# Transformer step with forgetting attention, retention, gated merge and MLP

A Trainium2 kernel in raw Bass, and a series of changes to it. Each change is traced through the code, then its result is given.

The sync engine loads weight units, the scalar engine rounds each to a high part, the vector engine subtracts to get the low part, and the tensor engine multiplies into the two PSUM banks of `pd`. Sixteen projection strips are copied into the two halves of `rows`, and the GPSIMD queue stores each half to DRAM with three DMAs counted on `stored`. A loop over eight heads, two per trip, then runs softmax attention with cumulative forget terms, while `turn_read` drains the projections that retention and the gates use later. Retention, the gated merge, the output projection and the MLP follow. Each `arena` call lays its buffers over those of the call before it, so the semaphores order the reuse of bytes as well as the flow of data.

## The inputs

The reference program's inputs, by name, type and shape:

~~~text
x_prompt: float32 [1, 1024, 1024]
x_sample: float32 [1, 32, 1024]
state_ret: float32 [1, 1, 4, 128, 256]
cache_fox_k: float32 [1, 1, 512, 8, 128]
cache_fox_v: float32 [1, 1, 512, 8, 128]
cache_fox_logf: float32 [1, 1, 512, 8]
meta_tokens: float32 [16, 1024]
norm1_g: float32 [1, 1024]
w_in: float32 [1, 1024, 8200]
b_forget: float32 [1, 8]
q_norm_g: float32 [1, 128]
k_norm_g: float32 [1, 128]
ret_gn_g: float32 [1, 1024]
w_ret_out: float32 [1, 1024, 1024]
w_fox_out: float32 [1, 1024, 1024]
w_o: float32 [1, 1024, 1024]
norm2_g: float32 [1, 1024]
w_ff1: float32 [1, 1024, 4096]
w_ff2: float32 [1, 4096, 1024]
~~~

## The kernel

This version passes the check below. Parts that the changes do not touch are left out, as marked.

~~~python
from contextlib import ExitStack
import concourse.bass as bass
from concourse import mybir
F32 = mybir.dt.float32
F32R = mybir.dt.float32r
ALU = mybir.AluOpType
ACT = mybir.ActivationFunctionType
AX = mybir.AxisListType
P = 128
D = 1024
KC = D // P
SEQ = 1024
NT = SEQ // P
NS = 32
NM = 16
NPAST = 512
NC = NPAST // P
TOUT = SEQ + NS
TALL = TOUT + NM
TPAD = (NT + 1) * P
NQ = NT + 1
FH = 8
RH = 4
RV = 256
EPS = 1e-6
SCALE = float(P) ** -0.5
NEG = -1e30
W_RQ, W_RV, W_RG, W_FQ, W_FK, W_FV, W_FF, W_GA, W_GB = 0, 1024, 2048, 3072, 4096, 5120, 6144, 6152, 7176
UNIT = 1024
NB = 2
def hybrid_step(nc, x_prompt, x_sample, state_ret, cache_k, cache_v, cache_logf, meta, norm1_g, w_in,
# ... lines 32 to 35 left out
    def sb(name, shape, dt=F32, stack=ctx):
        return stack.enter_context(nc.sbuf_tensor(name, shape, dt))
    def sem(name):
        return ctx.enter_context(nc.semaphore(name))
    def wait(eng, s, value):
        if not isinstance(value, int) or value > 0:
            eng.wait_ge(s, value)
# ... lines 43 to 64 left out
    def dram(name, shape, dt=F32):
        return nc.dram_tensor(name, shape, dt, kind="Internal").ap()
    pq = dram("q_rows", (NM + SEQ, D))
    sq = dram("q_rows_sample", (NS, D))
    prv = dram("rv_rows", (NM + SEQ, D))
    srv = dram("rv_rows_sample", (NS, D))
    rot = dram("rotated", (8, P, TALL))
    gates = dram("gates", (3 * KC, P, TOUT))
    negc = dram("neg_cumsum", (2, FH, SEQ + NM + NPAST + NS), F32R)
    foxT = dram("fox_out_T", (KC, P, TOUT))
    retT = dram("ret_out_T", (KC, P, TOUT))
    hrow = dram("h_rows", (TOUT, D))
    xh = sb("act_hi", [P, KC, TPAD], F32R)
    xl = sb("act_lo", [P, KC, TPAD], F32R)
# ... lines 79 to 89 left out
    lsum = sb("row_sum", [P, 2])
    linv = sb("row_sum_inv", [P, 2])
    bfT = sb("b_forget_col", [FH, 1])
    def arena(sizes):
        with ExitStack() as s:
            return [sb(n, shape, dt, s) for n, shape, dt in sizes]
    xt, xn, g1, xsq = arena([("x_rows", [P, NQ, D], F32), ("xn_rows", [P, 2, D], F32), ("norm1_bc", [P, D], F32), ("x_squares", [P, 2, D], F32)])
    lfc, cosT, sinT, rows, gq, gk, cst, crow, lfr, nchl, junk, lf = arena([
        ("lf_tmp", [FH, 2, TALL], F32), ("cos", [P, TALL], F32), ("sin", [P, TALL], F32),
        ("strip_rows", [P, 2, NQ, 256], F32), ("gq_bc", [P, P], F32), ("gk_bc", [P, P], F32),
        ("cumsum", [FH, TALL + NPAST], F32), ("cache_lf_rows", [P, NC, FH], F32),
        ("logf_rows", [P, NQ, FH], F32), ("negc_hl", [FH, 2, SEQ + NM + NPAST + NS], F32R), ("row_squares", [P, 18, P], F32), ("logf_T", [FH, TALL], F32)])
    (stage, _, _, prob, fst, pT, kcT, rtmp, kT, qrow, qsrow, krow, kmrow, ksrow, kcrow, ncr, vrow, vmrow, vsrow, vcrow,
     qT) = arena([
        ("stage", [P, 2, TALL], F32), ("cos_kept", [P, TALL], F32), ("sin_kept", [P, TALL], F32),
        ("probs", [P, 2, SEQ + NM], F32), ("fox_stage", [P, TOUT], F32), ("probsT", [P, NT + 1, P], F32),
        ("fkcT", [P, NPAST], F32), ("rot_tmp", [P, 2, 2, 360], F32), ("fkT", [P, SEQ + NM + NS], F32),
        ("fq_rows", [P, NT, P], F32), ("fq_rows_s", [NS, P], F32), ("fk_rows", [P, NT, P], F32),
        ("fk_rows_m", [NM, P], F32), ("fk_rows_s", [NS, P], F32), ("fk_rows_c", [P, NC, P], F32),
        ("negc_rows", [P, SEQ + NM + NPAST + NS], F32R), ("fv_rows", [P, NT, P], F32), ("fv_rows_m", [NM, P], F32), ("fv_rows_s", [NS, P], F32),
        ("fv_rows_c", [P, NC, P], F32),
        ("fqT", [P, TOUT], F32)])
    (_, mT, state, sTd, kd, qg, rvrow, rvm, rvs, yraw, bns, rgT, _, s0s, rqT, rkT, dec) = arena([
        ("stage_kept", [P, 2, TALL], F32), ("merged_T", [P, KC, TOUT], F32), ("ret_state", [P, RV], F32),
        ("scores_T", [P, 2, P], F32), ("k_decayed", [P, 2, P], F32), ("q_decayed", [P, 2, P], F32),
        ("rv_rows_sb", [P, NT, RV], F32), ("rv_rows_m", [NM, RV], F32), ("rv_rows_s", [NS, RV], F32),
        ("y_raw", [P, NQ, RV], F32), ("bn_stats", [P, NQ, 8], F32), ("ret_gate_T", [P, 2, TOUT], F32),
        ("attention_end", [P, 312], F32), ("sample_state", [P, RV], F32), ("rqT", [P, TALL], F32),
        ("rkT", [P, TALL], F32), ("decay", [P, 264], F32)])
    _, _, _, araw0, _, mtmp, _, araw1 = arena([
        ("stage_kept2", [P, 2, TALL], F32), ("merged_T_kept", [P, KC, TOUT], F32), ("ret_state_kept", [P, RV], F32),
        ("ret_out_back0", [P, 3, TOUT], F32), ("x_again_kept", [P, 3008], F32), ("gated", [P, 2, 352], F32),
        ("kept", [P, 1504], F32), ("ret_out_back1", [P, 3, TOUT], F32)])
    hsb, hn, xrow, g2, hsq = arena([("h_sb", [P, NQ, D], F32), ("hn_rows", [P, 2, D], F32),
                               ("x_again", [P, 2, NQ, 256], F32), ("norm2_bc", [P, D], F32), ("h_squares", [P, 2, D], F32)])
    yT, hback, yout, uh, ul, relu, usq = arena([
        ("y_T", [P, KC, TOUT], F32), ("h_back", [P, 2, D], F32), ("y_rows", [P, 2, D], F32),
        ("u_hi", [P, 4, TOUT], F32R), ("u_lo", [P, 4, TOUT], F32R), ("relu", [P, 2, 352], F32), ("u", [P, 2, 352], F32)])
    pd = ctx.enter_context(nc.psum_tensor("ps_dense", [P, NB, 512], F32))
    pt = ctx.enter_context(nc.psum_tensor("ps_turn", [P, 2, 512], F32))
    ps = ctx.enter_context(nc.psum_tensor("ps_scores", [P, 3 * 512], F32))
    po = ctx.enter_context(nc.psum_tensor("ps_out", [P, 512], F32))
# ... lines 132 to 151 left out
        def __init__(self, first, step=0, i=None):
            self.first, self.step, self.i = first, step, i
        def __add__(self, k):
            return At(self.first + k, self.step, self.i)
        def __sub__(self, k):
            return self + (-k)
        def mod(self, m):
            assert self.i is None or self.step % m == 0
            return self.first % m
        def times(self, m, plus=0):
            return At(self.first * m + plus, self.step * m, self.i).v
        def over(self, m):
            assert self.i is None or self.step % m == 0
            return At(self.first // m, self.step // m, self.i)
        @property
        def v(self):
            return self.first if self.i is None else self.i * self.step + self.first
    STRIPS = 16
    U_STRIP, N_STRIP = 1, 3
    U_TURN, N_TURN = U_STRIP + 2 * STRIPS, N_STRIP + NQ * STRIPS
    U_GB, N_GB = U_TURN + 3 * FH, N_TURN + 9 * FH
    U_FOX, N_FOX = U_GB + 8, N_GB + 24
    U_RET, N_RET = U_FOX + 8, N_FOX + 24
    U_WO, N_WO = U_RET + 8, N_RET + 24
    U_MLP, N_MLP = U_WO + 8, N_WO + 4 * NQ
    G_N = 36
    U_END = U_MLP + 64
    A_NORM1 = 2 * NQ
    A_FOX, A_RET, A_M, A_NORM2 = A_NORM1 + 24, A_NORM1 + 48, A_NORM1 + 72, A_NORM1 + 72 + 2 * NQ
    ST_STRIP = 48
    ST_TURN = ST_STRIP * STRIPS
    ST_GB = ST_TURN + 64 * FH
    ST_RET = ST_GB + 16 * 8
    def ring(u):
        return 1 + (u.first - U_TURN) % 3 if U_TURN <= u.first < U_GB else u.mod(4)
    def load_unit(sp, u, src):
        wait(sp, w_lo_s, (u - 1).v)
        k = src.shape[1]
        sp.dma_start(raw[:, u.mod(2), :].rearrange("p (k m) -> p k m", k=k), src).then_inc(w_in_s[u.mod(2)], 16)
    def split_hi(act, u, n):
        act.wait_ge(w_in_s[u.mod(2)], At(u.first // 2, u.step // 2, u.i).times(16, 16))
        wait(act, mm_done, n.v)
        nc.scalar.copy(wh[:, ring(u), :], raw[:, u.mod(2), :]).then_inc(w_hi_s, 1)
    def split_lo(dve, u):
        dve.wait_ge(w_hi_s, (u + 1).v)
        nc.vector.tensor_tensor(wl[:, ring(u), :], raw[:, u.mod(2), :], wh[:, ring(u), :],
                                ALU.subtract).then_inc(w_lo_s, 1)
# ... lines 199 to 211 left out
    def turned_step(pe, n, us, c, w, **kw):
        turned_piece(pe, n, us, c, w, 0, parts=1, **kw)
# ... lines 214 to 223 left out
    def strip_src(w, c):
        return [w[:, 4 * j:4 * j + 4, c] for j in range(2)]
    def link(dve, ins, chain):
        ins.then_inc(dch, 1)
        chain[0] = chain[0] + 1
        dve.wait_ge(dch, chain[0].v)
    def root_start(dve, src, w, inv, chain):
        link(dve, nc.vector.tensor_scalar(stat[:, 1, 0:w], src, inv, EPS, ALU.mult, ALU.add), chain)
# ... lines 232 to 238 left out
    def turn_rows_pe(pe, rows_ap, i, a_base, norm_base):
        pe.wait_ge(v_norm, norm_base + i + 1)
        for g in range(2):
            wait(pe, a_lo, a_base + max(2 * i + g - 1, 0))
            for c in range(4):
                mm = nc.tensor.transpose(pt[:, g, c * P:c * P + P],
                                         rows_ap[:, i % 2, (4 * g + c) * P:(4 * g + c + 1) * P], ident[:])
            mm.then_inc(t_done[g], 1)
    def resplit_hi(j, src):
        c, w = O3[j]
        for k in range(KC):
            nc.scalar.copy(xh[:, k, c:c + w], src[k][:, c:c + w]).then_inc(a_hi, 1)
# ... lines 251 to 257 left out
    def third_of(i):
        return min(2, (P * (i + 1) - 1) // O3[0][1])
    def third_last(j):
        return (O3[j][0] + O3[j][1] - 1) // P
    LAST_TURNS = [[[], [], []], [[0], [1], []], [[2], [3], [4]]]
    m_rows = [mT[:, k, :] for k in range(KC)]
    ret_rows = [(araw0, araw1)[k // 3][:, k % 3, :] for k in range(6)] + [rgT[:, e, :] for e in range(2)]
    def act_cols(x, i, g):
        return x[:, 4 * g:4 * g + 4, i * P:i * P + P]
    def turn_rows_act(act, i, t_base):
        for g in range(2):
            act.wait_ge(t_done[g], t_base[g] + i + 1)
            nc.scalar.copy(act_cols(xh, i, g), pt[:, g, :].rearrange("p (c t) -> p c t", c=4)).then_inc(a_hi, 1)
    def turn_rows_dve(dve, i, h_base, l_base=None):
        for g in range(2):
            dve.wait_ge(a_hi, h_base + 2 * i + g + 1)
            nc.vector.tensor_tensor(act_cols(xl, i, g), pt[:, g, :].rearrange("p (c t) -> p c t", c=4),
                                    act_cols(xh, i, g), ALU.subtract).then_inc(a_lo, 1)
# ... lines 276 to 285 left out
    GROUPS = att_groups()
    PER_BANK = [sum(g[2] == b for g in GROUPS) for b in range(2)]
    T_ATT = [NQ + 1, NQ + 1]
    T_NORM2 = [T_ATT[b] + FH * PER_BANK[b] for b in range(2)]
    T_FIN = [T_NORM2[b] + NQ for b in range(2)]
    def nth(g):
        return sum(x[2] == GROUPS[g][2] for x in GROUPS[:g])
    def step_groups(j):
        return [g for g in range(len(GROUPS)) if GROUPS[g][0] == j]
    NKEY = SEQ + NM
# ... lines 296 to 307 left out
    def prob_block(j, b):
        if j == NT:
            return b * P, (P if b < NC else NS)
        return (0, NM) if b == NT else (NM + b * P, P)
# ... lines 312 to 332 left out
    ATT = FH * 9
    E0, O0 = 1, 1
    CH = [(TOUT, NM)] + [(i * P, P) for i in range(NT)] + [(SEQ, NS)]
    NCH = len(CH)
    D_GQ, D_COL = P, 2 * P
    C_KP, C_KM, C_KS, C_GP, C_GS = range(5)
    RT_GROUPS = [(e, [(e, 4 * z + x, P) for x in range(4)]) for e in range(2) for z in range(2)]
# ... lines 340 to 364 left out
    def _(sp):
        sp.dma_start(ident[:], c_ident).then_inc(const_in, 16)
        def load_xrows(i):
            sp.dma_start(xt[:, i, :], xp[i * P:(i + 1) * P, :]).then_inc(x_in[i], 16)
# ... lines 369 to 382 left out
        def strip_units(u, c):
            for j in range(2):
                load_unit(sp, u + j, win[:, 4 * j:4 * j + 4, c])
# ... lines 386 to 397 left out
        def load_qk(h):
            hc = bass.ds(h.times(P), P)
            for dst, src in ((qrow[:], pq[NM:, hc].rearrange("(i p) d -> p i d", p=P)), (qsrow[:], sq[:, hc]),
                             (krow[:], pk[NM:, hc].rearrange("(i p) d -> p i d", p=P)), (kmrow[:], pk[0:NM, hc]),
                             (ksrow[:], sk[:, hc]), (kcrow[:], ck[:, hc].rearrange("(i p) d -> p i d", p=P))):
                sp.dma_start(dst, src).then_inc(ld_qk, 16)
        def load_v(h):
# ... lines 405 to 408 left out
            row = negc[:, bass.ds(h.v, 1), :].rearrange("a b n -> a (b n)")
            sp.dma_start(ncr[0:2, :].bitcast(F32), row.bitcast(F32)).then_inc(ld_n, 16)
        def turn_unit(h, q):
            load_unit(sp, At(U_TURN + 3 * h.first + q, 3 * h.step, h.i),
                      win[:, :, bass.ds(h.times(P, (W_RQ, W_RG, W_GA)[q]), P)])
        sp.wait_ge(stored, 8 * ST_STRIP)
        sp.wait_ge(lf_st, 64)
        load_qk(At(0))
        turn_unit(At(0), 0)
        turn_unit(At(0), 1)
        sp.wait_ge(stored, 12 * ST_STRIP)
        sp.wait_ge(ncr_zero, 1)
        load_v(At(0))
# ... lines 422 to 434 left out
        def branch_unit(x):
            w, q = ((win, x), (wfo, x - 8), (wro, x - 16))[x // 8]
            c = q * P + (W_GB if w is win else 0)
            load_unit(sp, At(U_GB + x), w[:, :, c:c + P])
        def load_gate(x, kind):
            sp.wait_ge(bank_free, N_FOX + 3 * (x - 1))
            sp.dma_start(stage[:, x % 2, 0:TOUT], gates[3 * (x % 8) + kind]).then_inc(g_in[x % 2], 16)
        def load_ret_qk(r):
            for dst, src in ((rqT[:], rot[r]), (rkT[:], rot[RH + r]), (dec[:], c_decay[r])):
                sp.dma_start(dst, src).then_inc(ld_r, 16)
        def load_ret_v(r):
            c = slice(r * RV, r * RV + RV)
            for dst, src in ((rvrow[:], prv[NM:, c].rearrange("(i p) d -> p i d", p=P)), (rvm[:], prv[0:NM, c]),
                             (rvs[:], srv[:, c])):
                sp.dma_start(dst, src).then_inc(ld_rv, 16)
        def load_ret_gate(r):
            for dst, src in ((s0s[:], st_in[r]), (rgT[:, 0, :], gates[6 * r]), (rgT[:, 1, :], gates[6 * r + 3])):
                sp.dma_start(dst, src).then_inc(ld_s, 16)
        for x in range(2):
            branch_unit(x)
        sp.wait_ge(stored, ST_TURN + 64 * 7)
        load_ret_qk(0)
        sp.dma_start(gnT[:], ret_gn_g.rearrange("a (k p) -> p (a k)", p=P), allow_slow_non_contiguous=True).then_inc(ld_g, 16)
# ... lines 458 to 460 left out
        branch_unit(3)
        sp.wait_ge(stored, ST_GB)
        load_ret_gate(0)
        for r in range(RH):
# ... lines 465 to 468 left out
            if r == 2:
                sp.wait_ge(stored, ST_RET)
            if fox:
                load_gate(x - 7, 2)
# ... lines 473 to 489 left out
            if r == 1:
                sp.wait_ge(stored, ST_RET - 16)
            if fox or r == 1:
                load_gate(x - 4, 2 if r < 3 else 1)
# ... lines 494 to 497 left out
        def load_x(s):
            c = slice(256 * s, 256 * s + 256)
            sp.dma_start(xrow[:, s % 2, 0:NT, :], xp[:, c].rearrange("(i p) d -> p i d", p=P)).then_inc(x2_in[s % 2], 16)
            sp.dma_start(xrow[0:NS, s % 2, NT, :], xs[:, c]).then_inc(x2_in[s % 2], 16)
        def wo_units(s):
            for j in range(2):
                load_unit(sp, At(U_WO + 2 * s + j), wout[:, 4 * j:4 * j + 4, 256 * s:256 * s + 256])
        for q in range(5):
            branch_unit(19 + q)
# ... lines 507 to 527 left out
        def hload(i):
            n = P if i < NT else NS
            sp.dma_start(hback[0:n, i % 2, :], hrow[i * P:i * P + n, :]).then_inc(hb_in[i % 2], 16)
# ... lines 531 to 540 left out
        sp.wait_ge(lf_st, 64)
        sp.wait_ge(stored, ST_RET)
        sp.wait_ge(r_sto, RH * 64)
    @block.gpsimd
    def _(pool):
        nc.gpsimd.memset(xt[:, NT, :], 0.0).then_inc(pad_ok, 1)
        def store_strip(s, prompt, sample, c, normed, n=None):
            if normed:
                pool.wait_ge(strip_ok, (s + 1).v)
            else:
                pool.wait_ge(bank_free, (n + NQ).v)
            src = rows[:, s.mod(2)]
            pool.dma_start(prompt[NM:, c].rearrange("(i p) d -> p i d", p=P), src[:, 0:NT, :]).then_inc(stored, 16)
            pool.wait_ge(stored, s.times(ST_STRIP, 16))
            pool.dma_start(sample[:, c], src[0:NS, NT, :]).then_inc(stored, 16)
            pool.dma_start(prompt[0:NM, c], src[NS:NS + NM, NT, :]).then_inc(stored, 16)
            pool.wait_ge(stored, s.times(ST_STRIP, ST_STRIP))
        def store_logf():
            pool.wait_ge(nc_ok, 1)
            pool.dma_start(negc.rearrange("a h n -> h a n").bitcast(F32), nchl[:].bitcast(F32)).then_inc(lf_st, 16)
            pool.wait_ge(lf_r, 1)
            pool.dma_start(plf[NM:, :].rearrange("(i p) h -> p i h", p=P), lfr[:, 0:NT, :]).then_inc(lf_st, 16)
            pool.dma_start(slf, lfr[0:NS, NT, :]).then_inc(lf_st, 16)
            pool.dma_start(plf[0:NM, :], lfr[NS:NS + NM, NT, :]).then_inc(lf_st, 16)
            pool.wait_ge(lf_st, 64)
        store_logf()
        for s in range(4):
            store_strip(At(s), pq, sq, slice(256 * s, 256 * s + 256), True)
        for kind, (p_rows, s_rows) in ((1, (pk, sk)), (2, (pv, sv)), (3, (prv, srv))):
# ... lines 570 to 573 left out
            if kind == 1:
                nc.gpsimd.memset(ncr[:].bitcast(F32), 0.0).then_inc(ncr_zero, 1)
        def row_of(x, h, m=1, k=0):
            return x[bass.ds(h.times(m, k), 1)].rearrange("a p n -> (a p) n")
        with pool.Fori(0, FH // 2) as i:
            for b in range(2):
                h = At(b, 2, i)
                pool.wait_ge(unit_v, h.times(1, 1))
                pool.dma_start(row_of(rot, h), stage[:, b, :]).then_inc(stored, 16)
                pool.wait_ge(stored, h.times(64, ST_TURN + 16))
                pool.wait_ge(bank_free, h.times(9, N_TURN + 6))
                pool.dma_start(row_of(gates, h, 3, 0), stage[:, 1 - b, 0:TOUT]).then_inc(stored, 16)
                pool.wait_ge(stored, h.times(64, ST_TURN + 32))
                pool.wait_ge(o_read, h.times(9, O0 + 9))
                pool.dma_start(row_of(foxT, h), fst[:]).then_inc(stored, 16)
                pool.wait_ge(stored, h.times(64, ST_TURN + 48))
                pool.wait_ge(bank_free, h.times(9, N_TURN + 9))
                pool.dma_start(row_of(gates, h, 3, 1), stage[:, b, 0:TOUT]).then_inc(stored, 16)
                pool.wait_ge(stored, h.times(64, ST_TURN + 64))
        nc.gpsimd.memset(yraw[:, NT, :], 0.0)
        nc.gpsimd.memset(bns[:, NT, :], 1.0).then_inc(yz_ok, 1)
        def ret_head(r, gb):
            def store_gb(q):
                pool.wait_ge(bank_free, r.times(12, N_GB + 3 * q + 3))
                pool.dma_start(row_of(gates, r, 12, 3 * q + 2), stage[:, q % 2, 0:TOUT]).then_inc(stored, 16)
                pool.wait_ge(stored, r.times(64, ST_GB + 16 * q + 16))
            if gb:
                store_gb(0)
# ... lines 602 to 619 left out
        for s in range(4):
            c = slice(256 * s, 256 * s + 256)
            pool.wait_ge(bank_free, N_WO + NQ * (s + 1))
            pool.dma_start(hrow[0:SEQ, c].rearrange("(i p) d -> p i d", p=P), hsb[:, 0:NT, c]).then_inc(h_st, 16)
            pool.dma_start(hrow[SEQ:, c], hsb[0:NS, NT, c]).then_inc(h_st, 16)
            pool.wait_ge(h_st, 32 * (s + 1))
        pool.wait_ge(v_norm, 2 * NQ)
        nc.gpsimd.memset(yT[:], 0.0).then_inc(y_zero, 1)
    @block.tensor
    def _(pe):
        pe.wait_ge(const_in, 48)
        for j, (c, w) in enumerate(T3):
            for i in ((0, 1, 2, 3, 4), (5, 6, 7), (8,))[j]:
                turn_rows_pe(pe, xn, i, 0, 0)
            pe.wait_ge(a_lo, 6 * j + 6)
            pe.wait_ge(w_lo_s, 1)
            turned_step(pe, At(j), 0, c, w)
        def strip(u, n):
            pe.wait_ge(w_lo_s, (u + 2).v)
            for i in range(NQ):
                strip_step(pe, n + i, u, i)
        def logf_turns():
            pe.wait_ge(small_in, 80)
            for c in range(NC):
                mm = nc.tensor.transpose(pt[0:FH, 0, c * P:c * P + P], crow[:, c, :], ident[:])
# ... lines 645 to 659 left out
        def tgroup(h, g):
# ... lines 661 to 665 left out
            else:
                for x, b in enumerate(blocks):
                    c, k = prob_block(j, b)
                    m, o = (NS, P + (x - 1) * NS) if j == NT and x else (P, x * P)
                    mm = nc.tensor.transpose(pt[0:k, bank, o:o + m], prob[0:m, j % 2, c:c + k], ident[0:m, 0:m])
            mm.then_inc(t_done[bank], 1)
        def turned_before(h, g):
            for b in range(2):
                pe.wait_ge(t_read[b], h.times(PER_BANK[b], T_READ0[b] + sum(x[2] == b for x in GROUPS[:g])))
        def scores(h, j):
# ... lines 676 to 679 left out
            if j < NT:
                n = NM + P * (j + 1)
                for a in range(0, n, 512):
                    b = min(n, a + 512)
                    d0 = max(a, n - P)
                    nc.tensor.matmul(ps[:, a:b], qT[:, j * P:j * P + P], kT[:, a:b], start=True, stop=False)
                    mm = nc.tensor.matmul(ps[:, a:b], onesr[:], ncr[:, a:b], start=False, stop=(d0 >= b))
                    if d0 < b:
                        mm = nc.tensor.matmul(ps[:, d0:b], identr[:], maskr[:, d0 - n + P:b - n + P], start=False, stop=True)
            else:
                q, o1 = qT[:, SEQ:TOUT], onesr[:, 0:NS].bitcast(F32)
                nr = ncr[:].bitcast(F32)
                nc.tensor.matmul(ps[0:NS, 0:512], q, kcT[:], start=True, stop=False)
                nc.tensor.matmul(ps[0:NS, 0:512], o1, nr[:, NKEY:NKEY + NPAST], start=False, stop=True)
                nc.tensor.matmul(ps[0:NS, 512:512 + NS], q, kT[:, NKEY:NKEY + NS], start=True, stop=False)
                nc.tensor.matmul(ps[0:NS, 512:512 + NS], o1, nr[:, NKEY + NPAST:], start=False, stop=False)
                mm = nc.tensor.matmul(ps[0:NS, 512:512 + NS], ident[:, 0:NS], maskr[:, 0:NS].bitcast(F32), start=False, stop=True)
            mm.then_inc(s_done, 1)
        def turn_probs(h, j):
            pe.wait_ge(p_done, h.times(9, j + 1))
            for g in step_groups(j)[:2]:
                tgroup(h, g)
        def weigh(h, j):
# ... lines 703 to 711 left out
            if j == NT:
                parts = [(b, vcrow[:, b, :], pT[:, b, 0:w]) for b in range(NC)] + [(NC, vsrow[:], pT[0:NS, NC, 0:w])]
            else:
                parts = [(b, vrow[:, b, :], pT[:, b, 0:w]) for b in range(j + 1)] + [(NT, vmrow[:], pT[0:NM, NT, 0:w])]
            for x, (b, v, p) in enumerate(parts):
                if b not in early and parts[x - 1][0] in early:
# ... lines 718 to 747 left out
        def ret_a(r, c):
            c0, m = CH[c]
            if c:
                pe.wait_ge(r_ad, r.times(NCH, c))
                nc.tensor.matmul(ps[0:m, 0:m], rkT[:, c0:c0 + m], rqT[:, c0:c0 + m], start=True, stop=True)
            nc.tensor.transpose(pt[0:m, 0, 0:P], rkT[:, c0:c0 + m], ident[:]).then_inc(r_a, 1)
# ... lines 754 to 826 left out
        def ff2(g, q, m, j, step):
            c, w = O3[j]
            turned_step(pe, At(N_MLP + G_N * g.first + 12 + step, G_N * g.step, g.i), (U_MLP + q) % 4, c, w,
                        hi=uh, lo=ul, kc=4, m0=m * P)
# ... lines 831 to 862 left out
    def _(act):
        def square1(i):
            act.wait_ge(x_in[i], 16 if i < NT else 32)
            wait(act, a_ssq, i - 1)
            nc.scalar.activation(xsq[:, i % 2, :], xt[:, i, :], ACT.Square, accum_out=stat[:, 0, i:i + 1]).then_inc(a_ssq, 1)
        def root1(b):
            act.wait_ge(ms_ok, b + 1)
            nc.scalar.activation(stat[:, 2, 3 * b:3 * b + 3], stat[:, 1, 3 * b:3 * b + 3], ACT.Sqrt).then_inc(a_root, 1)
# ... lines 871 to 895 left out
        def logf_rows():
            act.wait_ge(t_done[1], NQ + 1)
            nc.scalar.copy(lfr[:, 0:NT, :], pt[:, 1, 0:NT * FH].rearrange("p (i h) -> p i h", h=FH)).then_inc(t_read[1], 1)
            nc.scalar.copy(lfr[0:NS + NM, NT, :], pt[0:NS + NM, 1, NT * FH:NQ * FH]).then_inc(lf_r, 1)
        def strip(s, root, squares):
            u, n = At(U_STRIP + 2 * s.first, 2 * s.step, s.i), At(N_STRIP + NQ * s.first, NQ * s.step, s.i)
            for j in range(2):
                split_hi(act, u + 2 + j, n)
            if root:
                act.wait_ge(ssq_v, s.v)
                nc.scalar.activation(stat[:, 2, :], stat[:, 1, :], ACT.Sqrt).then_inc(a_root, 1)
            if squares:
                for i in range(NQ):
                    act.wait_ge(bank_free, (n + i + 1).v)
                    for e in range(2):
                        ins = nc.scalar.activation(junk[:, 2 * i + e, :], rows[:, s.mod(2), i, e * P:e * P + P], ACT.Square,
                                                   accum_out=stat[:, 0, 2 * i + e:2 * i + e + 1])
                ins.then_inc(ssq2, 1)
# ... lines 914 to 924 left out
        def exps(h, j):
            act.wait_ge(m_done, h.times(9, j + 1))
            m, n = (P, NM + P * (j + 1)) if j < NT else (NS, NPAST + NS)
            nc.scalar.activation(prob[0:m, j % 2, 0:n], ps[0:m, 0:n], ACT.Exp, bias=mx[0:m, j % 2:j % 2 + 1],
                                 accum_out=lsum[0:m, j % 2:j % 2 + 1]).then_inc(e_done, 1)
        def reads(h, gs):
            for g in gs:
                if GROUPS[g][2] == 1:
                    act.wait_ge(t_done[1], h.times(PER_BANK[1], T_ATT[1] + nth(g) + 1))
                    read_group(lambda o, i_: nc.scalar.copy(o, i_), g).then_inc(t_read[1], 1)
        def turn_split(h, x):
            split_hi(act, At(U_TURN + 3 * h.first + x, 3 * h.step, h.i),
                     At(N_TURN + 9 * h.first + 3 * x - 6, 9 * h.step, h.i))
        with act.Fori(0, FH // 2) as i:
            for b in range(2):
                h = At(b, 2, i)
                reads(h, range(4))
                act.wait_ge(stored, ST_TURN)
                reads(h, range(4, 6))
                exps(h, 0)
                for j in range(1, 9):
                    exps(h, j)
                    reads(h, step_groups(j - 1))
                    if j in (1, 3, 5):
                        turn_split(h, {1: 2, 3: 3, 5: 4}[j])
                reads(h, step_groups(8))
        def open_gate(x, i=None, step=0):
            act.wait_ge(g_in[x % 2], At(16 * (x // 2 + 1), 8 * step, i).v)
            nc.scalar.activation(stage[:, x % 2, 0:TOUT], stage[:, x % 2, 0:TOUT], ACT.Sigmoid).then_inc(g_ok, 1)
        def ret_head(r, fox):
            def split(x):
                split_hi(act, At(U_GB + 4 * r.first + x, 4, r.i), At(N_GB + 12 * r.first + 3 * x - 6, 12, r.i))
# ... lines 957 to 992 left out
        for s in range(4):
            for j in range(2):
                split_hi(act, At(U_WO + 2 * s + 2 + j), At(N_WO + NQ * s))
        def root3(b):
            act.wait_ge(r_v, RH + 1 + b)
            nc.scalar.activation(stat[:, 2, 3 * b:3 * b + 3], stat[:, 1, 3 * b:3 * b + 3], ACT.Sqrt).then_inc(a_root, 1)
# ... lines 999 to 1029 left out
    def _(dve):
# ... lines 1031 to 1036 left out
        def norm1_batch(b):
            dve.wait_ge(a_ssq, 3 * b + 3)
            c = slice(3 * b, 3 * b + 3)
            nc.vector.tensor_scalar(stat[:, 1, c], stat[:, 0, c], 1.0 / D, EPS, ALU.mult, ALU.add).then_inc(ms_ok, 1)
            dve.wait_ge(a_root, b + 1)
            root_end(dve, 3, 1.0, ch, 3 * b)
# ... lines 1043 to 1048 left out
        def forget_read(j):
            c, w = T3[j]
            dve.wait_ge(bf_in, 16)
            dve.wait_ge(mm_done, j + 1)
            nc.vector.tensor_scalar(lf[:, c:c + w], pd[0:FH, j % NB, 0:w], bfT[:, 0:1], None, ALU.add).then_inc(bank_free, 1)
        for i in range(NQ):
# ... lines 1055 to 1059 left out
            if i == 3:
                split_lo(dve, At(0))
            if i == 6:
                forget_read(0)
                split_lo(dve, At(1))
                split_lo(dve, At(2))
        turn_rows_dve(dve, NQ - 1, 0)
        forget_read(1)
# ... lines 1068 to 1070 left out
        def logf_rest():
# ... lines 1072 to 1077 left out
            dve.wait_ge(t_done[0], NQ + 1)
            nc.vector.tensor_copy(cst[:, NKEY:NKEY + NPAST], pt[0:FH, 0, :]).then_inc(t_read[0], 1)
            dve.wait_ge(t_read[0], 1)
            nc.vector.tensor_tensor_scan(cst[:, 0:NM], one[:, 0:NM], lf[:, TOUT:TALL], 0.0, ALU.mult, ALU.add).then_inc(o_read, 1)
            dve.wait_ge(o_read, 1)
            link(dve, nc.vector.tensor_tensor_scan(cst[:, NM:NKEY], one[:, 0:SEQ], lf[:, 0:SEQ], cst[:, NM - 1:NM], ALU.mult, ALU.add), ch)
            link(dve, nc.vector.tensor_tensor_scan(cst[:, NKEY:NKEY + NPAST], one[:, 0:NPAST], cst[:, NKEY:NKEY + NPAST], 0.0, ALU.mult, ALU.add), ch)
            link(dve, nc.vector.tensor_tensor_scan(cst[:, NKEY + NPAST:], one[:, 0:NS], lf[:, SEQ:TOUT], cst[:, NKEY + NPAST - 1:NKEY + NPAST], ALU.mult, ALU.add), ch)
            link(dve, nc.vector.tensor_scalar(nchl[:, 0, :], cst[:], -1.0, None, ALU.mult), ch)
            nc.vector.scalar_tensor_tensor(nchl[:, 1, :], cst[:], -1.0, nchl[:, 0, :], ALU.mult, ALU.subtract).then_inc(nc_ok, 1)
        def strip(s, gain=None, scale=None):
            u, n = At(U_STRIP + 2 * s.first, 2 * s.step, s.i), At(N_STRIP + NQ * s.first, NQ * s.step, s.i)
            for i in range(NQ):
                if i == 0:
                    wait(dve, stored, s.times(ST_STRIP, -ST_STRIP) if s.i is not None or s.first > 1 else 0)
                dve.wait_ge(mm_done, (n + i + 1).v)
                nc.vector.tensor_copy(rows[:, s.mod(2), i, :], pd[:, (n + i).mod(NB), 0:256]).then_inc(bank_free, 1)
                if i in (4, 5):
                    split_lo(dve, u + (i - 2))
                if gain is None:
                    continue
                if i == 0:
                    dve.wait_ge(ssq2, s.v)
                    nc.vector.tensor_scalar(stat[:, 1, :], stat[:, 0, :], 1.0 / P, EPS, ALU.mult, ALU.add).then_inc(ssq_v, 1)
                if i == 1:
                    dve.wait_ge(a_root, (s + 3).v)
                    root_end(dve, 18, scale, ch)
                if 1 <= i <= 3:
                    for x in range(3 * i - 3, 3 * i):
                        for e in range(2):
                            r = rows[:, 1 - s.mod(2), x, e * P:e * P + P]
                            ins = nc.vector.scalar_tensor_tensor(r, r, stat[:, 5, 2 * x + e:2 * x + e + 1], gain[:], ALU.mult, ALU.mult)
                if i == 3:
                    ins.then_inc(strip_ok, 1)
# ... lines 1112 to 1125 left out
        def maxes(h, j):
            dve.wait_ge(s_done, h.times(9, j + 1))
            m, n = (P, NM + P * (j + 1)) if j < NT else (NS, NPAST + NS)
            nc.vector.tensor_reduce(mx[0:m, j % 2:j % 2 + 1], ps[0:m, 0:n], AX.X, ALU.max, negate=True).then_inc(m_done, 1)
        def scale_probs(h, j):
            dve.wait_ge(e_done, h.times(9, E0 + j + 1))
            m, n = (P, NM + P * (j + 1)) if j < NT else (NS, NPAST + NS)
            link(dve, nc.vector.reciprocal(linv[0:m, j % 2:j % 2 + 1], lsum[0:m, j % 2:j % 2 + 1]), ch)
            nc.vector.tensor_scalar(prob[0:m, j % 2, 0:n], prob[0:m, j % 2, 0:n], linv[0:m, j % 2:j % 2 + 1], None,
                                    ALU.mult).then_inc(p_done, 1)
        def reads(h, gs):
            for g in gs:
                if GROUPS[g][2] == 0:
                    dve.wait_ge(t_done[0], h.times(PER_BANK[0], T_ATT[0] + nth(g) + 1))
                    read_group(lambda o, i_: nc.vector.tensor_copy(o, i_), g).then_inc(t_read[0], 1)
        def out_read(h, j):
            dve.wait_ge(o_done, h.times(9, j + 1))
            if j == 0:
                dve.wait_ge(stored, h.times(64, ST_TURN))
            w = NS if j == NT else P
            nc.vector.tensor_copy(fst[:, j * P:j * P + w], po[:, 0:w]).then_inc(o_read, 1)
        def turn_split(h, x):
            split_lo(dve, At(U_TURN + 3 * h.first + x, 3 * h.step, h.i))
        def turn_read(h, t):
            x, j = t // 3, t % 3
            c, w = (T3 if x == 0 else O3)[j]
            n = At(N_TURN + 9 * h.first + t, 9 * h.step, h.i)
            slot = (h.first + x) % 2
            if j == 0:
                dve.wait_ge(stored, h.times(64, ST_TURN + (-32, 0, 16)[x]))
            dve.wait_ge(mm_done, (n + 1).v)
            z = pd[:, n.mod(NB), 0:w]
            if x:
                nc.vector.tensor_copy(stage[:, slot, c:c + w], z).then_inc(bank_free, 1)
                return
            tmp = rtmp[:, n.mod(2)]
            nc.vector.tensor_tensor(tmp[:, 0, 0:w], z, cosT[:, c:c + w], ALU.mult)
            nc.vector.tensor_tensor(tmp[0:64, 1, 0:w], z[64:P], sinT[64:P, c:c + w], ALU.mult)
            nc.vector.tensor_tensor(tmp[64:P, 1, 0:w], z[0:64], sinT[0:64, c:c + w], ALU.mult).then_inc(bank_free, 1)
            dve.wait_ge(bank_free, (n + 1).v)
            ins = nc.vector.tensor_tensor(stage[:, slot, c:c + w], tmp[:, 0, 0:w], tmp[:, 1, 0:w], ALU.add)
            if j == 2:
                ins.then_inc(unit_v, 1)
        c0 = ch[0]
        with dve.Fori(0, FH // 2) as i:
            for b in range(2):
                h = At(b, 2, i)
                ch[0] = At(c0.first + 9 * b, 18, i)
                reads(h, range(3))
                turn_read(h, 0)
                reads(h, range(3, 4))
                dve.wait_ge(stored, ST_TURN)
                reads(h, range(4, 6))
                maxes(h, 0)
                turn_read(h, 1)
                for j in range(1, 9):
                    scale_probs(h, j - 1)
                    maxes(h, j)
                    if j in (2, 5, 8):
                        turn_read(h, {2: 3, 5: 5, 8: 7}[j])
                    reads(h, step_groups(j - 1))
                    if j in (1, 3, 6):
                        turn_read(h, {1: 2, 3: 4, 6: 6}[j])
                    out_read(h, j - 1)
                    if j in (1, 3, 5):
                        turn_split(h, {1: 2, 3: 3, 5: 4}[j])
                scale_probs(h, 8)
                reads(h, step_groups(8))
                turn_read(h, 8)
                out_read(h, 8)
# ... lines 1196 to 1206 left out
        def ret_bd(r, c):
            c0_, m = CH[c]
            dve.wait_ge(r_b, r.times(NCH, c + 1))
            U = ps[:, 1024:1024 + RV]
# ... lines 1211 to 1220 left out
        def gated(n, gate_count, slot, m, c, w, first):
            dve.wait_ge(g_ok, gate_count)
            dve.wait_ge(mm_done, (n + 1).v)
            z, gt = pd[:, n.mod(NB), 0:w], stage[:, slot, c:c + w]
            if first:
                nc.vector.tensor_tensor(m, z, gt, ALU.mult).then_inc(bank_free, 1)
# ... lines 1227 to 1230 left out
        def ret_head(r, fox):
            def read(t):
# ... lines 1233 to 1238 left out
                if t % 3 == 0:
                    dve.wait_ge(stored, r.times(64, ST_GB + 16 * (q - 1)))
                dve.wait_ge(mm_done, (n + 1).v)
                nc.vector.tensor_copy(stage[:, q % 2, c:c + w], pd[:, n.mod(NB), 0:w]).then_inc(bank_free, 1)
            def split(x):
                split_lo(dve, At(U_GB + 4 * r.first + x, 4, r.i))
            dve.wait_ge(ld_r, r.times(48, 48))
            ret_ad(r, 0)
# ... lines 1247 to 1275 left out
            for q, (e, tiles) in enumerate(RT_GROUPS):
# ... lines 1277 to 1282 left out
                else:
                    for ee in range(2):
                        ins = nc.vector.scalar_tensor_tensor(rgT[:, ee, SEQ:TOUT], pt[:, q % 2, P * ee:P * ee + NS],
                                                             gain(ee), rgT[:, ee, SEQ:TOUT], ALU.mult, ALU.mult)
                ins.then_inc(r_tr, 1)
                if q == 2:
# ... lines 1289 to 1305 left out
        for q in range(KC):
            split_lo(dve, At(U_RET + q + 2))
            for j, (c, w) in enumerate(O3):
                gated(At(N_RET + 3 * q + j), 9 + q, q % 2, mT[:, q, c:c + w], c, w, False)
                if q == KC - 1 and j < 2:
                    resplit_lo(dve, j, m_rows, A_RET)
        def norm2_batch(b):
            dve.wait_ge(a_ssq, NQ + 3 * b + 3)
            c = slice(3 * b, 3 * b + 3)
            nc.vector.tensor_scalar(stat[:, 1, c], stat[:, 0, c], 1.0 / D, EPS, ALU.mult, ALU.add).then_inc(r_v, 1)
            dve.wait_ge(a_root, 12 + RH + b)
            root_end(dve, 3, 1.0, ch, 3 * b)
        def norm2_row(i):
            norm_row(i, hsb, hn, g2, T_NORM2)
        def norm2_split(i):
            turn_rows_dve(dve, i, A_M)
        for s in range(4):
            dve.wait_ge(x2_in[s % 2], 32 * (s // 2 + 1))
            if s == 3:
                dve.wait_ge(g2_in, 16)
            for i in range(NQ):
                n = At(N_WO + NQ * s + i)
                if s == 0 and i == 0:
                    dve.wait_ge(bank_free, N_WO)
                if s == 0 and i == 2:
                    resplit_lo(dve, 2, m_rows, A_RET)
                if s == 0 and i == NT:
                    dve.wait_ge(hz_ok, 1)
                dve.wait_ge(mm_done, (n + 1).v)
                m = P if i < NT else NS
                nc.vector.tensor_tensor(hsb[0:m, i, 256 * s:256 * s + 256], pd[0:m, n.mod(NB), 0:256],
                                        xrow[0:m, s % 2, i, :], ALU.add).then_inc(bank_free, 1)
                if i in ((1, 2) if s == 3 else (4, 5)):
                    split_lo(dve, At(U_WO + 2 * s + (2 if i in (1, 4) else 3)))
                if s == 3 and i >= 3:
                    if i in (3, 6):
                        norm2_batch(i // 3 - 1)
                    norm2_row(i - 3)
                    if i >= 4:
                        norm2_split(i - 4)
        norm2_batch(2)
        for i in range(6, NQ):
            norm2_row(i)
            norm2_split(i - 1)
        norm2_split(NQ - 1)
        def mlp_group(g, tail):
            for q in range(4):
                split_lo(dve, At(U_MLP + q + 2, 8, g))
                for j, (c, w) in enumerate(O3):
                    n = At(N_MLP + 3 * q + j, G_N, g)
# ... lines 1356 to 1368 left out
            if tail:
                for q in range(2):
                    split_lo(dve, At(U_END - 2 + q))
                for j in range(3):
                    for q in range(4):
# ... lines 1374 to 1380 left out
            for q in range(4):
                split_lo(dve, At(U_MLP + 6 + q, 8, g))
                for m in range(2):
                    for j in range(3):
# ... lines 1385 to 1400 left out
_INS = ["x_prompt", "x_sample", "state_ret", "cache_fox_k", "cache_fox_v", "cache_fox_logf", "meta_tokens",
        "norm1_g", "w_in", "b_forget", "q_norm_g", "k_norm_g", "ret_gn_g", "w_ret_out", "w_fox_out", "w_o",
        "norm2_g", "w_ff1", "w_ff2"]
_OUTS = [(1, 1024, 1024), (1, 32, 1024), (1, 1, 4, 128, 256), (1, 1, 1040, 8, 128), (1, 1, 1040, 8, 128),
         (1, 1, 1040, 8), (1, 1, 4, 128, 256), (1, 1, 32, 8, 128), (1, 1, 32, 8, 128), (1, 1, 32, 8)]
def shape_constants():
# ... lines 1407 to 1409 left out
    mask = np.where(np.arange(P)[None, :] > np.arange(P)[:, None], f(NEG), f(0.0)).astype(f)
    pos = np.concatenate([np.arange(SEQ), NPAST + np.arange(NS), np.arange(NM) - NM]).astype(f)
    half = P // 2
    inv = (f(10000.0) ** (-np.arange(half, dtype=f) / f(half))).astype(f)
# ... lines 1414 to 1431 left out
def kernel(**inputs):
# ... lines 1433 to 1438 left out
    for name, a in named:
        a = np.ascontiguousarray(a)
        arrays[f"in_{name}"] = a
        args.append(nc.dram_tensor(f"in_{name}", a.shape, mybir.dt.from_np(a.dtype), kind="ExternalInput").ap())
    for i, shape in enumerate(_OUTS):
        args.append(nc.dram_tensor(f"out_{i}", shape, F32, kind="ExternalOutput").ap())
# ... lines 1445 to 1448 left out
~~~

## The check

Each version is built for the chip and then run in the instruction-level simulator with its race detector on. The run must end, and the outputs must be finite and agree with the reference within bounds. A version can fail by a data race (a PSUM bank conflict among them), a semaphore race, a deadlock, NaN or inf, wrong values, a read of memory that it has not written, or a refusal by the build. The simulator fills memory that was never written with NaN and refuses most reads of bytes that still belong to an earlier tile.

## Change 1, to the kernel above

~~~diff
--- before.py
+++ after.py
@@ -1166,6 +1166,7 @@
             ins = nc.vector.tensor_tensor(stage[:, slot, c:c + w], tmp[:, 0, 0:w], tmp[:, 1, 0:w], ALU.add)
             if j == 2:
                 ins.then_inc(unit_v, 1)
+        dve.wait_ge(stored, ST_TURN)
         c0 = ch[0]
         with dve.Fori(0, FH // 2) as i:
             for b in range(2):
@@ -1173,9 +1174,7 @@
                 ch[0] = At(c0.first + 9 * b, 18, i)
                 reads(h, range(3))
                 turn_read(h, 0)
-                reads(h, range(3, 4))
-                dve.wait_ge(stored, ST_TURN)
-                reads(h, range(4, 6))
+                reads(h, range(3, 6))
                 maxes(h, 0)
                 turn_read(h, 1)
                 for j in range(1, 9):
~~~

The change moves the vector engine's wait for `stored` to reach `ST_TURN` from inside the head loop to just before it, and merges the two `reads` calls it separated. Two things are to be checked: whether every store counted in `ST_TURN` can finish without vector work from inside the loop, and whether every vector write over `rows` bytes follows the last store that reads them.

`ST_TURN` is 48 × 16 = 768: sixteen strips with three stores of 16 each. `store_strip` waits on `strip_ok`, which `strip` raises, or on `bank_free >= n + NQ`, which for the last strip is 138 + 9 = 147. The first group of `turn_read` is number `N_TURN` = 147, so its increment makes 148 and none of the 147 comes from the loop. The store after the sixteenth strip waits for `unit_v`, which only the loop raises, so it is not among the 768. Every counted store finishes on work that precedes the moved wait.

In words per partition, `rows` covers 4288 to 8895. Over it lie `prob` (4288 to 6367), `fst` (to 7423), `pT` (to 8575) and the front of `kcT` (8576 to 9087). `scale_probs`, `out_read` and `reads` write these inside the loop, behind all 48 stores. `strip` refills a half only once `stored` reaches 48(s − 1), and its in-place scaling ends before `strip_ok`. `rtmp` starts at 9088 and `stage` ends at 2143. No vector write meets a pending store.

Verdict: it passes the check.

Result: the version passed the check.

## Change 2, to the kernel above

~~~diff
--- before.py
+++ after.py
@@ -99,16 +99,16 @@
         ("strip_rows", [P, 2, NQ, 256], F32), ("gq_bc", [P, P], F32), ("gk_bc", [P, P], F32),
         ("cumsum", [FH, TALL + NPAST], F32), ("cache_lf_rows", [P, NC, FH], F32),
         ("logf_rows", [P, NQ, FH], F32), ("negc_hl", [FH, 2, SEQ + NM + NPAST + NS], F32R), ("row_squares", [P, 18, P], F32), ("logf_T", [FH, TALL], F32)])
-    (stage, _, _, prob, fst, pT, kcT, rtmp, kT, qrow, qsrow, krow, kmrow, ksrow, kcrow, ncr, vrow, vmrow, vsrow, vcrow,
-     qT) = arena([
+    (stage, _, _, prob, fst, rtmp, pT, ncr, qrow, qsrow, krow, kmrow, ksrow, kcrow, vrow, vmrow, vsrow, vcrow,
+     qT, kT, kcT) = arena([
         ("stage", [P, 2, TALL], F32), ("cos_kept", [P, TALL], F32), ("sin_kept", [P, TALL], F32),
-        ("probs", [P, 2, SEQ + NM], F32), ("fox_stage", [P, TOUT], F32), ("probsT", [P, NT + 1, P], F32),
-        ("fkcT", [P, NPAST], F32), ("rot_tmp", [P, 2, 2, 360], F32), ("fkT", [P, SEQ + NM + NS], F32),
+        ("probs", [P, 2, SEQ + NM], F32), ("fox_stage", [P, TOUT], F32), ("rot_tmp", [P, 2, 2, 360], F32),
+        ("probsT", [P, NT + 1, P], F32), ("negc_rows", [P, SEQ + NM + NPAST + NS], F32R),
         ("fq_rows", [P, NT, P], F32), ("fq_rows_s", [NS, P], F32), ("fk_rows", [P, NT, P], F32),
         ("fk_rows_m", [NM, P], F32), ("fk_rows_s", [NS, P], F32), ("fk_rows_c", [P, NC, P], F32),
-        ("negc_rows", [P, SEQ + NM + NPAST + NS], F32R), ("fv_rows", [P, NT, P], F32), ("fv_rows_m", [NM, P], F32), ("fv_rows_s", [NS, P], F32),
+        ("fv_rows", [P, NT, P], F32), ("fv_rows_m", [NM, P], F32), ("fv_rows_s", [NS, P], F32),
         ("fv_rows_c", [P, NC, P], F32),
-        ("fqT", [P, TOUT], F32)])
+        ("fqT", [P, TOUT], F32), ("fkT", [P, SEQ + NM + NS], F32), ("fkcT", [P, NPAST], F32)])
     (_, mT, state, sTd, kd, qg, rvrow, rvm, rvs, yraw, bns, rgT, _, s0s, rqT, rkT, dec) = arena([
         ("stage_kept", [P, 2, TALL], F32), ("merged_T", [P, KC, TOUT], F32), ("ret_state", [P, RV], F32),
         ("scores_T", [P, 2, P], F32), ("k_decayed", [P, 2, P], F32), ("q_decayed", [P, 2, P], F32),
@@ -629,7 +629,7 @@
     def _(pe):
         pe.wait_ge(const_in, 48)
         for j, (c, w) in enumerate(T3):
-            for i in ((0, 1, 2, 3, 4), (5, 6, 7), (8,))[j]:
+            for i in range(3 * j, 3 * j + 3):
                 turn_rows_pe(pe, xn, i, 0, 0)
             pe.wait_ge(a_lo, 6 * j + 6)
             pe.wait_ge(w_lo_s, 1)
@@ -1087,13 +1087,13 @@
             nc.vector.scalar_tensor_tensor(nchl[:, 1, :], cst[:], -1.0, nchl[:, 0, :], ALU.mult, ALU.subtract).then_inc(nc_ok, 1)
         def strip(s, gain=None, scale=None):
             u, n = At(U_STRIP + 2 * s.first, 2 * s.step, s.i), At(N_STRIP + NQ * s.first, NQ * s.step, s.i)
+            for j in range(2):
+                split_lo(dve, u + 2 + j)
             for i in range(NQ):
                 if i == 0:
                     wait(dve, stored, s.times(ST_STRIP, -ST_STRIP) if s.i is not None or s.first > 1 else 0)
                 dve.wait_ge(mm_done, (n + i + 1).v)
                 nc.vector.tensor_copy(rows[:, s.mod(2), i, :], pd[:, (n + i).mod(NB), 0:256]).then_inc(bank_free, 1)
-                if i in (4, 5):
-                    split_lo(dve, u + (i - 2))
                 if gain is None:
                     continue
                 if i == 0:
@@ -1320,6 +1320,8 @@
         def norm2_split(i):
             turn_rows_dve(dve, i, A_M)
         for s in range(4):
+            for j in range(2):
+                split_lo(dve, At(U_WO + 2 * s + 2 + j))
             dve.wait_ge(x2_in[s % 2], 32 * (s // 2 + 1))
             if s == 3:
                 dve.wait_ge(g2_in, 16)
@@ -1335,8 +1337,6 @@
                 m = P if i < NT else NS
                 nc.vector.tensor_tensor(hsb[0:m, i, 256 * s:256 * s + 256], pd[0:m, n.mod(NB), 0:256],
                                         xrow[0:m, s % 2, i, :], ALU.add).then_inc(bank_free, 1)
-                if i in ((1, 2) if s == 3 else (4, 5)):
-                    split_lo(dve, At(U_WO + 2 * s + (2 if i in (1, 4) else 3)))
                 if s == 3 and i >= 3:
                     if i in (3, 6):
                         norm2_batch(i // 3 - 1)
~~~

The change reorders the attention arena, turns three row tiles before each third, and puts the `split_lo` pairs at the head of each strip and `w_o` pass. Two things are to be checked: whether the stores from `rows` have finished with the bytes under `rtmp` when `turn_read` first writes them, and whether each moved `split_lo` waits only on work that needs no later vector instruction.

In words per partition, `rows` covers 4288 to 8895 and its second half, which strip 15 uses, starts at 6592. The new arena puts `rtmp` at 7424 to 8863. Strip 15 takes `stored` from 720: its first store, of tiles 0 to 7, makes 736, and only then are the two stores of tile `NT` issued. The first head's `turn_read` waits for 768 − 32 = 736 and stands before `dve.wait_ge(stored, ST_TURN)`.

Group 147 is odd, so `tmp` is `rtmp[:, 1]`, and `tmp[0:64, 1, 0:w]` starts at word 8504. Three widths of at most 360 make 1072, so w is at least 352 and the write passes word 8640, where tile 8 begins. Partitions 0 to 47 there are what `src[0:NS, NT, :]` and `src[NS:NS + NM, NT, :]` still read. Those stores read `strip_rows` bytes that now belong to `rot_tmp`; a chip could store wrong rows.

A moved `split_lo` waits on `split_hi`, which waits for matmul groups numbered before its pass and a load behind units already split. That place holds.

Verdict: it reads memory that it has not written, or goes out of bounds.

Result: the version read memory that it had not written, or went out of bounds.

~~~text
RuntimeError: Attempt to read data for sbuf tensor strip_rows (id: 29) accessed memory that's potentially conflicting with
  - rot_tmp (line 37, 
~~~

## Change 3, on top of change 1

~~~diff
--- before.py
+++ after.py
@@ -99,16 +99,16 @@
         ("strip_rows", [P, 2, NQ, 256], F32), ("gq_bc", [P, P], F32), ("gk_bc", [P, P], F32),
         ("cumsum", [FH, TALL + NPAST], F32), ("cache_lf_rows", [P, NC, FH], F32),
         ("logf_rows", [P, NQ, FH], F32), ("negc_hl", [FH, 2, SEQ + NM + NPAST + NS], F32R), ("row_squares", [P, 18, P], F32), ("logf_T", [FH, TALL], F32)])
-    (stage, _, _, prob, fst, pT, kcT, rtmp, kT, qrow, qsrow, krow, kmrow, ksrow, kcrow, ncr, vrow, vmrow, vsrow, vcrow,
-     qT) = arena([
+    (stage, _, _, prob, fst, rtmp, pT, ncr, qrow, qsrow, krow, kmrow, ksrow, kcrow, vrow, vmrow, vsrow, vcrow,
+     qT, kT, kcT) = arena([
         ("stage", [P, 2, TALL], F32), ("cos_kept", [P, TALL], F32), ("sin_kept", [P, TALL], F32),
-        ("probs", [P, 2, SEQ + NM], F32), ("fox_stage", [P, TOUT], F32), ("probsT", [P, NT + 1, P], F32),
-        ("fkcT", [P, NPAST], F32), ("rot_tmp", [P, 2, 2, 360], F32), ("fkT", [P, SEQ + NM + NS], F32),
+        ("probs", [P, 2, SEQ + NM], F32), ("fox_stage", [P, TOUT], F32), ("rot_tmp", [P, 2, 2, 360], F32),
+        ("probsT", [P, NT + 1, P], F32), ("negc_rows", [P, SEQ + NM + NPAST + NS], F32R),
         ("fq_rows", [P, NT, P], F32), ("fq_rows_s", [NS, P], F32), ("fk_rows", [P, NT, P], F32),
         ("fk_rows_m", [NM, P], F32), ("fk_rows_s", [NS, P], F32), ("fk_rows_c", [P, NC, P], F32),
-        ("negc_rows", [P, SEQ + NM + NPAST + NS], F32R), ("fv_rows", [P, NT, P], F32), ("fv_rows_m", [NM, P], F32), ("fv_rows_s", [NS, P], F32),
+        ("fv_rows", [P, NT, P], F32), ("fv_rows_m", [NM, P], F32), ("fv_rows_s", [NS, P], F32),
         ("fv_rows_c", [P, NC, P], F32),
-        ("fqT", [P, TOUT], F32)])
+        ("fqT", [P, TOUT], F32), ("fkT", [P, SEQ + NM + NS], F32), ("fkcT", [P, NPAST], F32)])
     (_, mT, state, sTd, kd, qg, rvrow, rvm, rvs, yraw, bns, rgT, _, s0s, rqT, rkT, dec) = arena([
         ("stage_kept", [P, 2, TALL], F32), ("merged_T", [P, KC, TOUT], F32), ("ret_state", [P, RV], F32),
         ("scores_T", [P, 2, P], F32), ("k_decayed", [P, 2, P], F32), ("q_decayed", [P, 2, P], F32),
@@ -551,7 +551,6 @@
                 pool.wait_ge(bank_free, (n + NQ).v)
             src = rows[:, s.mod(2)]
             pool.dma_start(prompt[NM:, c].rearrange("(i p) d -> p i d", p=P), src[:, 0:NT, :]).then_inc(stored, 16)
-            pool.wait_ge(stored, s.times(ST_STRIP, 16))
             pool.dma_start(sample[:, c], src[0:NS, NT, :]).then_inc(stored, 16)
             pool.dma_start(prompt[0:NM, c], src[NS:NS + NM, NT, :]).then_inc(stored, 16)
             pool.wait_ge(stored, s.times(ST_STRIP, ST_STRIP))
@@ -629,7 +628,7 @@
     def _(pe):
         pe.wait_ge(const_in, 48)
         for j, (c, w) in enumerate(T3):
-            for i in ((0, 1, 2, 3, 4), (5, 6, 7), (8,))[j]:
+            for i in range(3 * j, 3 * j + 3):
                 turn_rows_pe(pe, xn, i, 0, 0)
             pe.wait_ge(a_lo, 6 * j + 6)
             pe.wait_ge(w_lo_s, 1)
@@ -938,9 +937,7 @@
         with act.Fori(0, FH // 2) as i:
             for b in range(2):
                 h = At(b, 2, i)
-                reads(h, range(4))
-                act.wait_ge(stored, ST_TURN)
-                reads(h, range(4, 6))
+                reads(h, range(6))
                 exps(h, 0)
                 for j in range(1, 9):
                     exps(h, j)
@@ -1087,13 +1084,13 @@
             nc.vector.scalar_tensor_tensor(nchl[:, 1, :], cst[:], -1.0, nchl[:, 0, :], ALU.mult, ALU.subtract).then_inc(nc_ok, 1)
         def strip(s, gain=None, scale=None):
             u, n = At(U_STRIP + 2 * s.first, 2 * s.step, s.i), At(N_STRIP + NQ * s.first, NQ * s.step, s.i)
+            for j in range(2):
+                split_lo(dve, u + 2 + j)
             for i in range(NQ):
                 if i == 0:
                     wait(dve, stored, s.times(ST_STRIP, -ST_STRIP) if s.i is not None or s.first > 1 else 0)
                 dve.wait_ge(mm_done, (n + i + 1).v)
                 nc.vector.tensor_copy(rows[:, s.mod(2), i, :], pd[:, (n + i).mod(NB), 0:256]).then_inc(bank_free, 1)
-                if i in (4, 5):
-                    split_lo(dve, u + (i - 2))
                 if gain is None:
                     continue
                 if i == 0:
@@ -1141,7 +1138,7 @@
         def out_read(h, j):
             dve.wait_ge(o_done, h.times(9, j + 1))
             if j == 0:
-                dve.wait_ge(stored, h.times(64, ST_TURN))
+                dve.wait_ge(stored, h.times(64, ST_TURN - 16))
             w = NS if j == NT else P
             nc.vector.tensor_copy(fst[:, j * P:j * P + w], po[:, 0:w]).then_inc(o_read, 1)
         def turn_split(h, x):
@@ -1319,6 +1316,8 @@
         def norm2_split(i):
             turn_rows_dve(dve, i, A_M)
         for s in range(4):
+            for j in range(2):
+                split_lo(dve, At(U_WO + 2 * s + 2 + j))
             dve.wait_ge(x2_in[s % 2], 32 * (s // 2 + 1))
             if s == 3:
                 dve.wait_ge(g2_in, 16)
@@ -1334,8 +1333,6 @@
                 m = P if i < NT else NS
                 nc.vector.tensor_tensor(hsb[0:m, i, 256 * s:256 * s + 256], pd[0:m, n.mod(NB), 0:256],
                                         xrow[0:m, s % 2, i, :], ALU.add).then_inc(bank_free, 1)
-                if i in ((1, 2) if s == 3 else (4, 5)):
-                    split_lo(dve, At(U_WO + 2 * s + (2 if i in (1, 4) else 3)))
                 if s == 3 and i >= 3:
                     if i in (3, 6):
                         norm2_batch(i // 3 - 1)
~~~

The change reorders the attention arena, drops a wait in `store_strip` and the scalar engine's `ST_TURN` wait, lowers the `out_read` threshold, and moves row turns and `split_lo` calls. Two things are to be checked: whether the first write of `rtmp` follows every store from the `rows` bytes under it, and whether no wait on `stored` depends on which of a strip's three stores lands first.

In words per partition, the new arena puts `rtmp` at 7424 to 8863, inside the second half of `rows` (6592 to 8895), from which strip 15 is stored. `dve.wait_ge(stored, ST_TURN)` stands before the head loop and is kept. It asks for 768 = 16 × 48, every store from `rows`, and the store after those waits for `unit_v`, raised by a later `turn_read`. The first write of `rtmp` follows this wait on the vector queue, so it follows all 48 stores. `exps` writes `prob` behind `m_done`, a vector increment also behind the wait. The scalar `reads` that lose their wait, of which the scalar engine copies only group 5 ahead of `exps(h, 0)`, fill part of `kcT`; `qT`, `kT` and `kcT` are now at words 16336 to 18975, past `rows`.

With the inner wait gone, a strip's three stores are in flight together between 48s and 48s + 48, and the pool waits for 48s + 48 before the next strip. `strip` waits at 48(s − 1), the sync engine at `8 * ST_STRIP` and `12 * ST_STRIP`, and the vector engine at 768: whole strips only. The first head's 736 in `turn_read` and 752 in `out_read` come after the vector engine has seen 768. For later heads these thresholds fall on stores that the pool waits for one by one; 752 + 64h is the `foxT` store of head h − 1, the one that reads `fst`. No wait depends on landing order.

Verdict: it passes the check.

Result: the version passed the check.

## Change 4, on top of change 3

~~~diff
--- before.py
+++ after.py
@@ -551,6 +551,7 @@
                 pool.wait_ge(bank_free, (n + NQ).v)
             src = rows[:, s.mod(2)]
             pool.dma_start(prompt[NM:, c].rearrange("(i p) d -> p i d", p=P), src[:, 0:NT, :]).then_inc(stored, 16)
+            pool.wait_ge(stored, s.times(ST_STRIP, 16))
             pool.dma_start(sample[:, c], src[0:NS, NT, :]).then_inc(stored, 16)
             pool.dma_start(prompt[0:NM, c], src[NS:NS + NM, NT, :]).then_inc(stored, 16)
             pool.wait_ge(stored, s.times(ST_STRIP, ST_STRIP))
@@ -628,7 +629,7 @@
     def _(pe):
         pe.wait_ge(const_in, 48)
         for j, (c, w) in enumerate(T3):
-            for i in range(3 * j, 3 * j + 3):
+            for i in ((0, 1, 2, 3, 4), (5, 6, 7), (8,))[j]:
                 turn_rows_pe(pe, xn, i, 0, 0)
             pe.wait_ge(a_lo, 6 * j + 6)
             pe.wait_ge(w_lo_s, 1)
@@ -1138,7 +1139,7 @@
         def out_read(h, j):
             dve.wait_ge(o_done, h.times(9, j + 1))
             if j == 0:
-                dve.wait_ge(stored, h.times(64, ST_TURN - 16))
+                dve.wait_ge(stored, h.times(64, ST_TURN))
             w = NS if j == NT else P
             nc.vector.tensor_copy(fst[:, j * P:j * P + w], po[:, 0:w]).then_inc(o_read, 1)
         def turn_split(h, x):
~~~

The change restores the wait between the first and second store in `store_strip`, the five, three and one grouping of row turns, and the `ST_TURN` threshold in `out_read`. Two things are to be checked: whether the last stores from `rows` finish before `turn_read` writes `rtmp` over those bytes, and whether the stores that `out_read` awaits can complete without that same `out_read`.

In words per partition, `rtmp` is 7424 to 8863 and the second half of `rows`, which strip 15 uses, is 6592 to 8895. In the version it starts from, `dve.wait_ge(stored, ST_TURN)` stands ahead of the head loop, and the diff leaves it there. 768 is 16 strips × 48, and the next store on the pool waits for `unit_v`, which `turn_read` raises later. Every read of `rows` by a store has therefore ended before the first `turn_read` is issued. The restored pool wait, 48s + 16, can be met only by a strip's first store, since the other two are issued after it.

`out_read` now waits for 768 + 64h. For head 0 that is already reached. For head h it counts the four stores of head h − 1. These wait for `unit_v` of h, `bank_free` of 9h + 144, `o_read` of 9h + 1 and `bank_free` of 9h + 147. `o_read` holds one scan and nine `out_read` calls per head, so 9h + 1 is complete at `out_read(h - 1, 8)`; `turn_read(h - 1, 8)` comes before that. None needs head h, so there is no circle.

Verdict: it passes the check.

Result: the version passed the check.

## Change 5, to the kernel above

~~~diff
--- before.py
+++ after.py
@@ -551,7 +551,6 @@
                 pool.wait_ge(bank_free, (n + NQ).v)
             src = rows[:, s.mod(2)]
             pool.dma_start(prompt[NM:, c].rearrange("(i p) d -> p i d", p=P), src[:, 0:NT, :]).then_inc(stored, 16)
-            pool.wait_ge(stored, s.times(ST_STRIP, 16))
             pool.dma_start(sample[:, c], src[0:NS, NT, :]).then_inc(stored, 16)
             pool.dma_start(prompt[0:NM, c], src[NS:NS + NM, NT, :]).then_inc(stored, 16)
             pool.wait_ge(stored, s.times(ST_STRIP, ST_STRIP))
~~~

The change removes the wait between the first and second store in `store_strip`, so that a strip's three stores may be in flight together on `stored`. Two things are to be checked: whether the first head's `turn_read` wait at `ST_TURN - 32` is sound whichever of the three stores raise `stored`, and whether `strip` overwrites a half of `rows` only after all three stores from it.

When strip 15 starts, `stored` is 720: the pool has waited for all of strip 14. The deleted line made the second and third stores wait until the first had brought the count to 736. Now all three are in flight, each adding 16. On the vector side `turn_read(h, 0)` of head 0 waits for `h.times(64, ST_TURN + (-32, 0, 16)[x])` = 736, and the loop's wait for `ST_TURN` comes only after it. Under the Trainium skill, page "DMA: Bandwidth & Descriptors", an intermediate count on a shared semaphore does not say which transfer finished, so 736 may come from any of the three. That is a semaphore race. After the wait `turn_read` writes `rtmp` (words 9088 to 10527) and `stage` (below 2144), while `rows` is 4288 to 8895, so on a chip those writes would touch no pending store.

`strip` waits for 48(s − 1) before refilling a half. The pool still waits for 48s + 48 at the end of each strip, so a multiple of 48 is reached only when all three stores of a strip have landed. This place holds; the wait at 736 is the break.

Verdict: it fails with a semaphore race.

Result: the version failed with a semaphore race.

~~~text
SemaphoreRace: DVE (I-12722) waits for semaphore $141 stored >= 736, which can be met by Pool (I-792) (incremented it to 688), Pool (I-795) (incremented it to 704), Pool (I-796) (incremented it to 720), Pool (I-809) (incremented it to 736) and also by Pool (I-792) (incremented it to 688), Pool (I-795) (incremented it to 704), Pool (I-796) (incremented it to 720), Pool (I-815) (incremented it to 768): on hardware the wait may pass after either.
~~~

## Change 6, on top of change 3

~~~diff
--- before.py
+++ after.py
@@ -1163,7 +1163,6 @@
             ins = nc.vector.tensor_tensor(stage[:, slot, c:c + w], tmp[:, 0, 0:w], tmp[:, 1, 0:w], ALU.add)
             if j == 2:
                 ins.then_inc(unit_v, 1)
-        dve.wait_ge(stored, ST_TURN)
         c0 = ch[0]
         with dve.Fori(0, FH // 2) as i:
             for b in range(2):
~~~

The change removes the vector engine's wait for `stored` to reach `ST_TURN` just before the head loop. Two things are to be checked: whether the first `turn_read` writes `rtmp` only after all stores from the `rows` bytes beneath it have landed, and whether the first writes of `prob` and `fst` are ordered after the last stores from `rows`.

`rtmp` is words 7424 to 8863, and the second half of `rows`, held by strip 15, is 6592 to 8895. Strip 15's three stores leave together from 720, since `store_strip` has no wait between them. With the line gone, the vector engine's first wait in the loop on these stores is the first head's 736 in `turn_read`. Any of the three can supply that 16; the Trainium skill, page "DMA: Bandwidth & Descriptors", says such a count does not name the data that landed. The wait is a semaphore race. The harm is real: group 147 takes `rtmp[:, 1]`, words 8144 to 8863, over tiles 6 to 8 that pending stores read.

`prob` (4288 to 6367) lies in the first half. Strip 14 was complete at 720, and `exps` follows `maxes`, issued after the 736 wait, so `prob` is ordered. `fst` (6368 to 7423) reaches tiles 0 to 3 of the second half. `out_read` waits for 752, which any two of the three stores can supply, so that wait is ambiguous too. That second fault comes later, because `out_read` follows `turn_read(h, 0)` on the vector queue.

Verdict: it fails with a semaphore race.

Result: the version failed with a semaphore race.

~~~text
SemaphoreRace: DVE (I-12721) waits for semaphore $141 stored >= 736, which can be met by Pool (I-792) (incremented it to 688), Pool (I-795) (incremented it to 704), Pool (I-796) (incremented it to 720), Pool (I-809) (incremented it to 736) and also by Pool (I-792) (incremented it to 688), Pool (I-795) (incremented it to 704), Pool (I-796) (incremented it to 720), Pool (I-815) (incremented it to 768): on hardware the wait may pass after either.
~~~
